# A change to a kernel

A Trainium2 kernel in Tile. Each change is traced through the code before it is run; then its result is given, and at the end why.

## The inputs

From the reference program:

~~~python
D_MODEL = 1024
BATCH = 1
SEQ = 128
DEPTH = 2
DEC_BATCH = 1
DEC_SEQ = 512
PAST_LEN = 128
GRID_W = 64
N_MIXERS = 4
GROUP_WIDTH = D_MODEL // N_MIXERS
HEAD_DIM = 64
N_HEADS = GROUP_WIDTH // HEAD_DIM
WIN_KV_HEADS = 2
WIN_GROUPS = N_HEADS // WIN_KV_HEADS
WINDOW = 128
WIN_BLOCK = 128
Q_BLOCK = 128
DIFF_DIM = HEAD_DIM // 2
REC_CHUNK = 16
FFN_HIDDEN = ((8 * D_MODEL // 3 + 255) // 256) * 256
ROPE_BASE = 10000.0
EPS = 1e-6
MASK_VALUE = -1e30
SPLIT_SIZES = ((GROUP_WIDTH,) * 4
               + (GROUP_WIDTH, WIN_KV_HEADS * HEAD_DIM, WIN_KV_HEADS * HEAD_DIM)
               + (GROUP_WIDTH,) * 3
               + (GROUP_WIDTH,) * 5)
IN_WIDTH = sum(SPLIT_SIZES)
SPLIT_POINTS = tuple(int(s) for s in np.cumsum(SPLIT_SIZES)[:-1])
kernel_name = 'hybrid_prefix_diffusion_step'
F32 = jnp.float32
~~~

The reference program's inputs, by name, type and shape:

~~~text
x_prompt: float32 [1, 128, 1024]
x_sample: float32 [1, 512, 1024]
state_ret: float32 [1, 2, 2, 4, 64, 64]
cache_win_k: float32 [1, 2, 2, 128, 64]
cache_win_v: float32 [1, 2, 2, 128, 64]
cache_diff_k: float32 [1, 2, 4, 2, 128, 32]
cache_diff_v: float32 [1, 2, 4, 128, 64]
state_hgrn: float32 [1, 2, 2, 4, 64, 64]
c: float32 [1, 1024]
c_ctx: float32 [1024]
norm1_g: float32 [2, 1024]
norm2_g: float32 [2, 1024]
w_ada: float32 [2, 1024, 6144]
b_ada: float32 [2, 6144]
w_in: float32 [2, 1024, 3584]
ret_decay: float32 [2, 2, 4]
ret_norm_g: float32 [2, 256]
win_q_norm: float32 [2, 64]
win_k_norm: float32 [2, 64]
win_sink: float32 [2, 4]
diff_q_norm: float32 [2, 32]
diff_k_norm: float32 [2, 32]
diff_lambda: float32 [2, 4, 32]
diff_norm_g: float32 [2, 256]
hgrn_lb_logits: float32 [2, 2, 256]
hgrn_norm_g: float32 [2, 256]
w_out: float32 [2, 1024, 1024]
w_ffn_in: float32 [2, 1024, 5632]
w_ffn_out: float32 [2, 2816, 1024]
~~~

## The kernel

This version passes the check below. Parts that the changes do not touch are left out, as marked.

~~~python
# ... lines 1 to 5 stand in the diff
from concourse import mybir
from concourse._compat import with_exitstack
F32 = mybir.dt.float32
F32R = mybir.dt.float32r
U8 = mybir.dt.uint8
AF = mybir.ActivationFunctionType
ALU = mybir.AluOpType
AX = mybir.AxisListType
P = 128
DM = 1024
KT = DM // P
DEPTH = 2
CTX = 128
LAT = 512
TOK = CTX + LAT
HALF = TOK // 2
HD = 64
# ... lines 23 to 27 left out
MIXERS = dict(H0="0A", H1="1B", R0="2C", R1="3D", D0="4E", D1="5F", W="6G")
# ... lines 29 to 35 left out
OUT_ORDER = (6, 7, 0, 1, 4, 5, 2, 3)
OUT_K = (HGR0, HGR0 + 1, RET0, RET0 + 1, DIF0, DIF0 + 1, WIN0, WIN0 + 1)
TABLE = {AF.Exp: "natural_log_exp_and_others", AF.Ln: "natural_log_exp_and_others",
# ... lines 39 to 45 stand in the diff
    left = {letters[0]: list(IN_TILES[m]) for m, letters in MIXERS.items()}
    return [left[c].pop(0) for c in SCHEDULE[l] if c in left]
class Weave:
    def __init__(self, slots):
        self.slots = dict(slots)
# ... lines 51 to 57 left out
    def give(self, **held):
        for t, n in held.items():
            self.slots[t] += n
# ... lines 61 to 67 left out
    def run(self, schedule, jobs):
        for name in schedule:
            if name in jobs:
                need, fn = jobs[name].pop(0)
                self.take(need)
                fn()
            else:
                self.step(name)
        assert not self.chains and not any(jobs.values()), (self.chains, jobs)
@with_exitstack
def hybrid_step(ctx: ExitStack, tc: tile.TileContext, i, o):
    nc = tc.nc
    PSUM = bass.MemoryType.PSUM
    cst = ctx.enter_context(tc.tile_pool(name="cst", bufs=1))
    lay = ctx.enter_context(tc.tile_pool(name="lay", bufs=1))
    big = ctx.enter_context(tc.tile_pool(name="big", bufs=1))
    wp = ctx.enter_context(tc.tile_pool(name="wp", bufs=3))
    dr = ctx.enter_context(tc.tile_pool(name="dr", bufs=1, space=bass.MemoryType.DRAM))
    wk = ctx.enter_context(tc.tile_pool(name="wk", bufs=1))
# ... lines 87 to 96 stand in the diff
        return t
    def ps_acc():
        return psp.tile([P, 512], F32, tag="acc", name="acc", bufs=2)
    def ps_s():
        return psp.tile([P, 2, 512], F32, tag="S", name="S", bufs=2)
    def ps_t():
        return psp.tile([P, 512], F32, tag="T", name="T", bufs=1)
    def ps_o():
        return psp.tile([P, 512], F32, tag="O", name="O", bufs=1)
    def pair(tag, bufs, dt=F32):
        return wk.tile([P, 2, TOK], dt, tag=tag, name=tag, bufs=bufs)
    def landing():
        t = wk.tile([P, TOK + KEYS], F32, tag="land", name="land", bufs=2)
        return t[:, 0:TOK], t[:, TOK:]
    def one(tag, bufs, cols=TOK, dt=F32):
        return wk.tile([P, cols], dt, tag=tag, name=tag, bufs=bufs)
    def t512(cols=LAT):
        return one("t512", 3, cols)
    def spare():
        return big.tile([P, 2, TOK], F32, tag="hT", name="hT", bufs=8)
# ... lines 117 to 135 stand in the diff
    cT = cst.tile([P, KT, 32], F32, name="cT")
    G.memset(cT, 0.0)
    craw = cst.tile([P, KT, 2], F32, name="craw")
    DMA.dma_start(out=craw, in_=i["cond"])
    act(cT[:, :, 0:2], craw, AF.Silu)
# ... lines 141 to 148 left out
    ident = load_const("ident", [P, P])
# ... lines 150 to 174 left out
    def raw_tile():
        return wp.tile([P, KT, P], F32, tag="raw", name="raw", bufs=2)
    def load_w(src, nk):
        raw = raw_tile()
# ... lines 179 to 185 stand in the diff
        while len(loaded) < min(len(queue), n):
            loaded.append(load_w(*queue[len(loaded)]))
    def next_w():
# ... lines 189 to 191 left out
        w, loaded[j] = loaded[j], None
        return w, queue[j][1]
    def dense_half(w, k0, xs_, evac, hf, ps):
# ... lines 195 to 203 stand in the diff
        big_ps = ps_s() if wide else None
        for hf in range(2):
            dense_half(w, 0, xs_[:nk], evac, hf, (big_ps[:, hf] if wide else ps_acc())[:, 0:HALF])
    def dense_by_half(xs_, evac, norm, x=None):
        ws = [next_w()[0] for _ in range(2)]
        for hf in range(2):
            for n in range(KT):
                dense_half(ws[n // 4], 2 * (n % 4), xs_, evac(n), hf, ps_acc()[:, 0:HALF])
                if norm:
                    norm.add(n, hf, x)
# ... lines 214 to 219 left out
                norm.shift(hf)
    biases = [None]
    def ada(l, r, mod, room, keep):
# ... lines 223 to 230 stand in the diff
        def step(k):
            if k == 0 and not keep:
                load(0)
# ... lines 234 to 237 left out
            raw = box.pop(k)
            if k == 0 and r == 1:
                biases[0] = load_lay(l, "b_ada", [P, 6, KT])
            if k == 0:
                box["sum"] = wk.tile([P, 256], F32, tag="ada", name="ada", bufs=1)
# ... lines 243 to 248 left out
            else:
# ... lines 250 to 253 left out
                else:
                    V.tensor_tensor(out=sb, in0=sb, in1=ps[:, 0:256], op=ALU.add)
            if k == KT - 1:
                if r == 2:
                    weave.give(g1=1)
                tr = t512()[:, 0:256]
                V.transpose(out=tr, in_=sb)
                V.tensor_tensor(out=mod[:, r], in0=tr.rearrange("p (b c) -> p b c", c=32)[:, :, 0:2],
                                in1=biases[0][:, r, :, None].to_broadcast([P, KT, 2]), op=ALU.add)
        return [lambda k=k: step(k) for k in range(KT)]
    def mod_scale(mod, r, g):
        sc = lay.tile([P, KT, 2], F32, tag=f"sc{r}", name=f"sc{r}", bufs=1)
# ... lines 266 to 291 stand in the diff
        S.activation(t, y, AF.Square, scale=math.sqrt(0.5 / n))
        V.scalar_tensor_tensor(out=t, in0=ps, scalar=EPS * n, in1=t, op0=ALU.add, op1=ALU.mult)
        V.scalar_tensor_tensor(out=y, in0=t, scalar=-1.5, in1=y, op0=ALU.add, op1=ALU.mult)
    def new_h():
        return [big.tile([P, 2, TOK], F32R, tag="hT", name="hT", bufs=8) for _ in range(KT)]
    class Norm:
        CUTS = ((0, 0, CTX), (1, CTX, HALF)), ((1, HALF, TOK),)
        def __init__(self, sc, mod, r_sh, hs):
            self.sc, self.mod, self.r_sh, self.hs = sc, mod, r_sh, hs
            self.sums = [None, None]
            self.count = [0, 0]
            self.y = [None, None]
        def add(self, k, hf, x):
            sl = slice(hf * HALF, (hf + 1) * HALF)
# ... lines 306 to 310 left out
            sq = t512()[:, 0:HALF] if j > 1 else a
# ... lines 312 to 322 left out
        def scale(self, hf, x):
            if hf == 0:
                self.ts = [pair("h_QK", 2) for _ in range(2)] + [pair("h_at", 1), pair("h_XY", 1)]
            for k in range(KT):
                for c, a, b in self.CUTS[hf]:
                    V.scalar_tensor_tensor(out=self.ts[k // 2][:, k % 2, a:b], in0=x[k][:, a:b],
                                           scalar=self.sc[:, k, c:c + 1],
                                           in1=self.y[hf][:, a - hf * HALF:b - hf * HALF],
                                           op0=ALU.mult, op1=ALU.mult)
        def shift(self, hf):
            for k in range(KT):
                h, t = self.hs[k], self.ts[k // 2][:, k % 2]
                for c, a, b in self.CUTS[hf]:
                    sh = self.mod[:, self.r_sh, k, c:c + 1]
                    S.activation(h[:, 0, a:b], t[:, a:b], AF.Identity, bias=sh)
# ... lines 338 to 351 stand in the diff
        V.tensor_tensor(out=m[:, 1], in0=ob, in1=r32(m[:, 0]), op=ALU.subtract)
        return m
    def to_tok(src):
# ... lines 355 to 362 stand in the diff
        half = 16 >> (ti // 2)
# ... lines 364 to 371 stand in the diff
        G.tensor_tensor(out=t[:, 1], in0=src, in1=r32(t[:, 0]), op=ALU.subtract)
        return t
    def q_parts(src):
        return parts(src, "st", 4, TOK)
# ... lines 376 to 390 stand in the diff
        t = one("n_sq", 2)
        act(t, g, AF.Sigmoid)
        G.tensor_tensor(out=g, in0=g, in1=t, op=ALU.mult)
    def hgrn(l, hp, lb, gain, ms):
# ... lines 395 to 397 left out
        jobs = [lambda j=j, d=d: in_tile(copy_to(d))
                for j, d in enumerate((q, PR[:, 0], PR[:, 1], vraw, gate))]
        return jobs, lambda: hgrn_chain(l, hp, qg, PR, vraw, lb, gain, ms)
    H_LAND = dict(h_qg=1, h_PR=1, vraw=1)
    def hgrn_chain(l, hp, qg, PR, vraw, lb, gain, ms):
        q, gate = qg[:, 0], qg[:, 1]
        yield dict(vtok=1, h_kk=1, h_XY=1, h_at=1)
        vtok = to_tok(vraw)
        weave.give(vraw=1)
# ... lines 407 to 409 left out
        yield dict(n_sq=1)
        silu_gate(gate)
        weave.give(n_sq=1)
        act(XY, PR, AF.Sigmoid)
        act(kk, PR, AF.Sigmoid, scale=-1.0)
        for d in range(2):
            lbv, omv = lb[:, d, hp, 0:1], lb[:, d, hp, 1:2]
            V.tensor_scalar(out=XY[:, d], in0=XY[:, d], scalar1=omv, scalar2=lbv, op0=ALU.mult, op1=ALU.add)
            V.tensor_scalar(out=kk[:, d], in0=kk[:, d], scalar1=omv, scalar2=None, op0=ALU.mult)
        V.tensor_scalar(out=PR, in0=XY, scalar1=1e-30, scalar2=LN_LO, op0=ALU.max, op1=ALU.min)
        V.tensor_scalar(out=XY, in0=XY, scalar1=LN_LO, scalar2=None, op0=ALU.max)
        act(XY, XY, AF.Ln)
        act(PR, PR, AF.Ln, scale=1.0 / LN_LO)
        V.tensor_tensor(out=PR, in0=PR, in1=XY, op=ALU.add)
        Pf, Rb = PR[:, 0], PR[:, 1]
        Xf, Yb = XY[:, 0], XY[:, 1]
        kF, kB = kk[:, 0], kk[:, 1]
        at = pair("h_at", 1).rearrange("p a (c t) -> p a c t", t=P)
        def scores(K, Q, li):
# ... lines 429 to 439 stand in the diff
                    for a in range(2):
                        V.copy_predicated(at[:, a, c0:c1], lmask[:, li, None, :].to_broadcast([P, n, P]),
                                          ps[:, a, 0:n * P].rearrange("p (n t) -> p n t", t=P))
        yield dict(h_QK=1)
        qk = pair("h_QK", 2)
        G.tensor_tensor(out=qk[:, 1], in0=kF, in1=kB, op=ALU.add)
        scores(qk[:, 1], q, None)
        weave.give(h_QK=1)
        for li, h in enumerate(LEVELS):
            yield dict(h_QK=1)
# ... lines 450 to 452 left out
            Q, K = qk[:, 0], qk[:, 1]
# ... lines 454 to 487 left out
        yield dict(h_QK=2)
        KE = pair("h_QK", 2)
        act(KE, XY, AF.Exp)
        V.tensor_tensor(out=KE, in0=KE, in1=kk, op=ALU.mult)
        QE = pair("h_QK", 2)
# ... lines 493 to 495 left out
        st = [dict(), dict()]
        for d in range(2):
            yield dict(O=1)
            s0 = wk.tile([P, HD], F32, tag=f"h_s{d}", name=f"h_s{d}", bufs=4)
            DMA.dma_start(out=s0, in_=i["s_hgrn"][l, d, hp])
            order = (1, 2, 3, 4) if d == 0 else (4, 3, 2, 1)
            st[d][order[0]] = s0
            for n_, c in enumerate((0,) + order[:3]):
# ... lines 504 to 507 left out
                pu = ps_o()
# ... lines 509 to 511 left out
                for a in range(2):
                    r = slice(64 * a, 64 * a + 64)
                    if c == 0:
                        S.copy(sn[r], pu[r, r])
                    else:
                        V.scalar_tensor_tensor(out=sn[r], in0=st[d][c][r], scalar=decv[r, d, c:c + 1], in1=pu[r, r],
                                               op0=ALU.mult, op1=ALU.add)
                if c == 0:
                    DMA.dma_start(out=o["s_hgrn"][l, d, hp], in_=sn)
                else:
                    st[d][order[n_]] = sn
            weave.give(O=1)
# ... lines 524 to 540 stand in the diff
        S.copy(ob[:, CTX:TOK], po_l)
        yield
        yield from finish_mix(ob, gain[:, hp:hp + 1], gate)
        weave.give(h_qg=1, h_PR=1, h_kk=1, h_XY=1, h_at=1, vtok=1)
        yield dict(hT=1)
        ms[HGR0 + hp] = split_mix(ob)
        weave.give(mH=1, **{f"x{HGR0 + hp}": 1})
    def retention(l, rp, ra, gain, ms):
        (q, k), gate, vraw = landing(), x_tile(R_GATE[rp]), one("vraw", 1)
        k = k[:, 0:TOK]
        jobs = [lambda: in_tile(copy_to(q)),
                lambda: in_tile(lambda hf, sl, ps: S.mul(k[:, sl], ps, HD ** -0.5)),
# ... lines 553 to 556 left out
    def ret_chain(l, rp, q, k, gate, vraw, ra, gain, ms):
        hr = [slice(64 * a, 64 * a + 64) for a in range(2)]
        apply_rope(k[:, CTX:TOK], 0)
        apply_rope(q[:, CTX:TOK], 0)
        yield dict(n_sq=1)
        silu_gate(gate)
        weave.give(n_sq=1)
        yield dict(vtok=1)
        vtok = to_tok(vraw)
        weave.give(vraw=1)
        yield dict(st=1, kst=1)
        K, Q = k_parts(k), q_parts(q)
        yield
        ps = ps_t()
        tp(ps[:, 0:P], k[:, 0:P], ident)
        kgs = []
        for d in range(2):
            kg = wk.tile([P, P], F32, tag="ktok", name="ktok", bufs=2)
            for a in range(2):
# ... lines 576 to 583 stand in the diff
        DMA.dma_start(out=o["s_ret"][l, rp], in_=so)
        qx = {f"x{WIN0}": 1, f"x{WIN0 + 1}": 1}
        yield qx
        s0 = wk.tile([P, 2, HD], F32, tag="r_s0", name="r_s0", bufs=1)
        DMA.dma_start(out=s0, in_=i["s_ret"][l, rp])
        t = t512()
        G.iota(t, pattern=[[1, LAT]], base=1, channel_multiplier=0, allow_small_or_imprecise_dtypes=True)
        qes = []
        for d in range(2):
            qe = x_tile(WIN0 + d)[:, 0:LAT]
            act(qe, t, AF.Exp, scale=ra["sc"][:, rp, d:d + 1], bias=ra["bi"][:, rp, d:d + 1])
            V.tensor_tensor(out=qe, in0=qe, in1=q[:, CTX:TOK], op=ALU.mult)
            qes.append(qe)
        weave.give(land=1)
        tzs = []
        for a in range(2):
# ... lines 600 to 602 left out
            G.iota(tz, pattern=[[1, DELTA_W]], base=-384, channel_multiplier=-1, allow_small_or_imprecise_dtypes=True)
            for c0 in (0, DELTA_W // 2):
                te = t512()[:, 0:DELTA_W // 2]
                tc_ = tz[:, c0:c0 + DELTA_W // 2]
                V.tensor_scalar(out=te, in0=tc_, scalar1=ra["hn"][:, 0, h:h + 1], scalar2=None, op0=ALU.mult)
                V.scalar_tensor_tensor(out=tc_, in0=tc_, scalar=ra["hp"][:, 1, h:h + 1], in1=te,
                                       op0=ALU.mult, op1=ALU.min)
            act(tz, tz, AF.Exp)
            G.tensor_tensor(out=tz[:, 384:384 + P], in0=tz[:, 384:384 + P], in1=ident, op=ALU.add)
            tzs.append(tz)
# ... lines 613 to 621 stand in the diff
            c = slice(CTX + s * P, CTX + (s + 1) * P) if s < 4 else slice(0, CTX)
            qs = slice(CTX, TOK) if s < 4 else slice(0, CTX)
            w = LAT if s < 4 else CTX
            j0 = 384 - s * P if s < 4 else 384
            ps = ps_s()
            scores([ps[:, a] for a in range(2)], slice(0, w), K, c, Q, qs, hr)
            ats = []
            for a in range(2):
                at = t512()
                V.tensor_tensor(out=at[:, 0:w], in0=ps[:, a, 0:w], in1=tzs[a][:, j0:j0 + w], op=ALU.mult)
                ats.append(at)
# ... lines 633 to 640 stand in the diff
        weave.give(vtok=1, **{f"x{R_GATE[rp]}": 1})
        yield dict(hT=1)
        ms[RET0 + rp] = split_mix(ob)
        weave.give(mR=1)
    def diff(l, dp, dg, neglam, gain, ms):
        (q, k), vraw = landing(), one("vraw", 1)
        jobs = [lambda: in_tile(copy_to(q)), lambda: in_tile(copy_to(k)), lambda: in_tile(copy_to(vraw))]
        return jobs, lambda: diff_chain(l, dp, q, k, vraw, dg, neglam, gain, ms)
    D_LAND = dict(land=1, vraw=1)
    def diff_chain(l, dp, q, k, vraw, dg, neglam, gain, ms):
        DMA.dma_start(out=o["dv"][l, dp], in_=vraw[:, 0:CTX])
        DMA.dma_start(out=k[:, TOK:KEYS], in_=i["c_dk"][l, dp])
        yield dict(vc=1, vtok=1)
        vtok = to_tok(vraw)
        weave.give(vraw=1)
        vc = wk.tile([P, P], F32, tag="vc", name="vc", bufs=3)
# ... lines 657 to 663 left out
        yield dict(st=1, kst=1)
        K, Q = k_parts(k), q_parts(q)
        weave.give(land=1)
        scale = 32 ** -0.5
        held = {"st": 1, "kst": 1, f"x{DIF0 + dp}": 1}
        more = {} if dp else {"tz": 2, f"x{WIN0}": 1, f"x{WIN0 + 1}": 1}
        held.update(more)
        yield {f"x{DIF0 + dp}": 1, **more}
        ob = x_tile(DIF0 + dp)
        def soft(qt, a):
            nk = 1 if qt == 0 else 5
            if dp:
                pp = spare()
                pp = [pp[:, m] for m in range(2)]
            elif a:
                pp = [one("tz", 2, TOK) for m in range(2)]
            else:
                pp = [x_tile(WIN0 + m) for m in range(2)]
            ss = small(2, "d_ss")
            W = nk * P
            hw = P if qt == 0 else HALF
# ... lines 685 to 693 stand in the diff
                V.tensor_reduce(out=m1, in_=ps[:, 0:nh, 0:hw], axis=AX.XY, op=ALU.max)
                V.tensor_scalar(out=nb, in0=m1, scalar1=-scale, scalar2=None, op0=ALU.mult)
# ... lines 696 to 734 stand in the diff
            if dp:
                weave.give(hT=2)
        yield from finish_mix(ob, gain[:, dp:dp + 1], None)
        weave.give(vc=1, vtok=1, **held)
        yield dict(hT=1)
        ms[DIF0 + dp] = split_mix(ob)
        weave.give(mD=1)
    def window(l, wg, sink, ms):
        kv, qq = landing(), landing()
        dst = (kv[1], kv[0], qq[0], qq[1])
        jobs = [lambda d=d: in_tile(copy_to(d)) for d in dst]
        return jobs, lambda: win_chain(l, *dst, wg, sink, ms)
    W_LAND = dict(land=2)
    def win_chain(l, k, v, q0, q1, wg, sink, ms):
        DMA.dma_start(out=o["wv"][l], in_=v[:, 0:CTX])
        DMA.dma_start(out=k[:, TOK:KEYS], in_=i["c_wk"][l])
        yield dict(vc=1, vtok=1)
        vc = wk.tile([P, P], F32, tag="vc", name="vc", bufs=3)
        DMA.dma_start(out=vc, in_=i["c_wv"][l])
        vtok = to_tok(v)
# ... lines 755 to 757 left out
        yield dict(kst=1)
        K = k_parts(k)
        weave.give(land=1)
        Qs = []
        for q in (q0, q1):
# ... lines 763 to 765 left out
            Qs.append(q_parts(q[:, 0:TOK]))
        weave.give(land=1)
        held = {"st": 2, "kst": 1, f"x{WIN0}": 1, f"x{WIN0 + 1}": 1}
        yield {f"x{WIN0}": 1, f"x{WIN0 + 1}": 1}
        heads = [slice(64 * g, 64 * g + 64) for g in range(2)]
# ... lines 771 to 774 left out
                (((3 * P, 3 * P, 0),), (0, None), ("t3", "t4", "c")))
        obs = [x_tile(WIN0 + g) for g in range(2)]
        def soft(t, qt):
# ... lines 778 to 786 stand in the diff
                    V.tensor_tensor(out=blk, in0=blk, in1=wmask[:, e:e + 1].to_broadcast([P, 2, P]), op=ALU.add)
            m = small(2, "w_m")
            V.tensor_reduce(out=m, in_=ps[:, :, 0:W], axis=AX.X, op=ALU.max)
            nb, es, ss = small(2, "w_nb"), small(2, "w_es"), small(2, "w_ss")
            hh = slice(2 * t, 2 * t + 2)
            V.scalar_tensor_tensor(out=nb, in0=m, scalar=-HD ** -0.5, in1=sink[:, 1, hh], op0=ALU.mult, op1=ALU.min)
            V.tensor_tensor(out=es, in0=nb, in1=sink[:, 0, hh], op=ALU.add)
            pp = spare()
            for u in range(2):
                act(pp[:, u, 0:W], ps[:, u, 0:W], AF.Exp, scale=HD ** -0.5, bias=nb[:, u:u + 1],
                             accum_out=ss[:, u:u + 1])
            act(es, es, AF.Exp)
            V.tensor_tensor(out=ss, in0=ss, in1=es, op=ALU.add)
            V.reciprocal(ss, ss)
            for u in range(2):
                V.tensor_scalar(out=pp[:, u, 0:W], in0=pp[:, u, 0:W], scalar1=ss[:, u:u + 1], scalar2=None,
                                op0=ALU.mult)
            return pp
        def turn(qt, pp):
            n = len(plan[qt][2])
# ... lines 807 to 814 stand in the diff
            return pts
        def pv(t, qt, pts):
# ... lines 817 to 826 stand in the diff
            for qt in range(5):
                yield dict(hT=1)
                pp = soft(g, qt)
                yield
                pts = turn(qt, pp)
                yield dict(O=1)
                pv(g, qt, pts)
                weave.give(hT=1, O=1)
            ms[WIN0 + g] = obs[g]
            left[0] -= 1
            if not left[0]:
                weave.give(vc=1, vtok=1, **held)
# ... lines 839 to 851 left out
    def layer_scalars(l):
# ... lines 853 to 858 left out
        for nm, src, shp in (("dd", rdd, [P, 2, 2]), ("hp", rdh, [P, 2, NH])):
# ... lines 860 to 868 left out
        V.tensor_scalar(out=hn, in0=ra["hp"], scalar1=-1.0, scalar2=None, op0=ALU.mult)
# ... lines 870 to 878 left out
        V.tensor_scalar(out=sk[:, 1], in0=skr, scalar1=-1.0, scalar2=None, op0=ALU.mult)
# ... lines 880 to 882 left out
        V.tensor_tensor(out=dlp, in0=dlv[:, :, 0], in1=dlv[:, :, 1], op=ALU.mult)
        dls = lay.tile([P, 4], F32, tag="dls", name="dls", bufs=1)
        V.tensor_reduce(out=dls[:, 0:2], in_=dlp, axis=AX.X, op=ALU.add)
        act(dls[:, 0:2], dls[:, 0:2], AF.Exp)
        V.tensor_tensor(out=dls[:, 2:3], in0=dls[:, 1:2], in1=dls[:, 0:1], op=ALU.subtract)
        V.tensor_scalar(out=dls[:, 3:4], in0=dls[:, 2:3], scalar1=-lam_init, scalar2=None, op0=ALU.add)
        neglam = dls[:, 3:4]
        dgn = lay.tile([P, 2], F32, tag="dgn", name="dgn", bufs=1)
        V.tensor_scalar(out=dgn, in0=gains[:, 2:4], scalar1=1.0 - lam_init, scalar2=None, op0=ALU.mult)
# ... lines 892 to 895 left out
    for hf in range(2):
        for k in range(KT):
            norm.add(k, hf, x)
# ... lines 899 to 901 left out
    for f in ada(0, 1, mod, room("st", 4), True):
# ... lines 903 to 905 left out
    for hf in range(2):
        norm.scale(hf, x)
    prefetch(2)
    for f in ada(0, 0, mod, room("st", 4), True):
# ... lines 910 to 917 stand in the diff
    lmf = pair("h_QK", 2).rearrange("p u t -> p (u t)")[:, 0:len(LEVELS) * P].rearrange("p (l t) -> p l t", t=P)
    DMA.dma_start(out=lmf, in_=i["lmask"])
    G.tensor_copy(lmask, lmf)
    pcol = load_const("pcol", [P, 2])
# ... lines 922 to 924 left out
    V.tensor_tensor(out=lmx, in0=lbl[:, 0], in1=lbl[:, 1], op=ALU.max)
    V.tensor_tensor(out=lbl, in0=lbl, in1=lmx[:, None, :].to_broadcast([P, DEPTH, 4]), op=ALU.subtract)
    act(lbl, lbl, AF.Exp)
    V.tensor_tensor(out=lmx, in0=lbl[:, 0], in1=lbl[:, 1], op=ALU.add)
    V.reciprocal(lmx, lmx)
    V.tensor_tensor(out=lbl, in0=lbl, in1=lmx[:, None, :].to_broadcast([P, DEPTH, 4]), op=ALU.mult)
    lba = cst.tile([P, DEPTH, 4, 2], F32, name="lba")
    V.tensor_tensor(out=lba[:, 0, :, 0], in0=lbl[:, 0], in1=lbl[:, 0], op=ALU.subtract)
    V.tensor_tensor(out=lmx, in0=lbl[:, 0], in1=lbl[:, 1], op=ALU.add)
    V.tensor_tensor(out=lba[:, 1, :, 0], in0=lmx, in1=lbl[:, 1], op=ALU.subtract)
    V.tensor_scalar(out=lba[:, :, :, 1], in0=lba[:, :, :, 0], scalar1=-1.0, scalar2=1.0, op0=ALU.mult, op1=ALU.add)
    small_l = layer_scalars(0)
    for l in range(DEPTH):
        gains, qkg, ra, sk, neglam, dgn = small_l
# ... lines 939 to 980 left out
        def out_part(m, n0, per, k0, hf):
            if hf == 0:
                box["w"] = next_w()[0]
            nk = KT // per
# ... lines 985 to 1014 left out
        weave.take(dict(hT=1))
        weave.slots["hT"] = 0
        weave.give(x0=1, x1=1, x6=1, x7=1, h_kk=1, land=1)
# ... lines 1018 to 1048 left out
        for hf in range(2):
            sl = slice(hf * HALF, (hf + 1) * HALF)
            for k in range(KT):
                DMA.dma_start(out=(o["yT"] if l == DEPTH - 1 else xs)[k][:, sl], in_=x[k][:, sl])
        if l + 1 < DEPTH:
            mod = mod_n
def _tables():
    f = np.float32
    t = {}
# ... lines 1058 to 1065 stand in the diff
    for base, half in ((0, 16), (2, 8)):
        inv = (np.float32(10000.0) ** (-np.arange(half, dtype=f) / f(half))).astype(f)
        for p in range(P):
            ax, h, k = (p // (2 * half)) % 2, (p // half) % 2, p % half
            ang = ((row if ax == 0 else col) * inv[k]).astype(f).astype(np.float64)
            rope[p, base] = np.cos(ang)
            rope[p, base + 1] = np.sin(ang) * (-1.0 if h == 0 else 1.0)
    t["rope"] = rope
    j, c = np.arange(P)[:, None], np.arange(P)[None, :]
    big = f(-1e30)
    L = np.where(c >= j, f(0), big).astype(f)
    R = np.where(c <= j, f(0), big).astype(f)
# ... lines 1078 to 1084 left out
def _layout(a):
    L = DEPTH
# ... lines 1087 to 1093 left out
    heads = np.array([0, 2, 1, 3])
    wq = (heads[:, None] * HD + np.arange(HD)).reshape(-1)
    cols = np.arange(3584)
# ... lines 1097 to 1101 left out
    rows = np.arange(DM)
    rows[WIN0 * P:WIN0 * P + 256] = WIN0 * P + wq
    wo = a["w_out"][:, rows].reshape(L, KT, P, KT, P)[:, list(OUT_K)].transpose(0, 3, 2, 1, 4)
    for nm, k0, k1 in (("w_oa", 0, 4), ("w_ob", 4, 6), ("w_oc", 6, 8)):
        per = KT // (k1 - k0)
# ... lines 1107 to 1131 left out
def _unlayout(r):
    L = DEPTH
    y = np.ascontiguousarray(r["yT"].reshape(DM, TOK).T)
    s_ret = r["s_ret"].transpose(0, 3, 1, 2, 4).reshape(L, 2, NH, 64, 64)
    wk = r["wk"].reshape(L, 2, 64, P).transpose(0, 1, 3, 2)
# ... lines 1137 to 1140 left out
    return tuple(np.ascontiguousarray(v) for v in out)
def kernel(**inputs):
# ... lines 1143 to 1146 left out
    ins = {k: nc.dram_tensor(f"in_{k}", v.shape, mybir.dt.from_np(v.dtype), kind="ExternalInput").ap()
# ... lines 1148 to 1153 left out
~~~

## The check

Each version is built for the chip and then run in the instruction-level simulator with its race detector on. The run must end, and the outputs must be finite and agree with the reference within bounds. A version can fail by a data race, a semaphore race, a deadlock, NaN or inf, wrong values, a read of memory that it has not written, or a refusal by the build. The simulator fills memory that was never written with NaN and refuses most reads of bytes that still belong to an earlier tile. Tile gives a tile its slot at its first write; tiles of one tag take their slots in the order in which the code first writes them, while other ready work may be reordered; a deadlock over slots is found when the kernel is built.

## Change 1, to the kernel above

~~~diff
--- before.py
+++ after.py
@@ -1,5 +1,5 @@
 import math
-from contextlib import ExitStack
+from contextlib import ExitStack, contextmanager
 import numpy as np
 import concourse.bass as bass
 import concourse.tile as tile
@@ -39,7 +39,7 @@
          AF.Silu: "silu_and_others", AF.Sigmoid: "sigmoid_and_others"}
 HID_TAGS = (("h_qg", 1), ("h_kk", 1), ("h_PR", 1), ("h_XY", 1), ("land", 2), ("land", 2), ("st", 4), ("st", 4))
 SLOTS = dict(h_qg=1, h_PR=1, h_kk=1, h_XY=1, h_at=1, vraw=1, vtok=3, h_QK=2, O=1, land=2, st=4, kst=2, tz=2, vc=3,
-             hT=0, n_sq=2, diag=3, mH=0, mR=0, g1=0, mD=0, x0=1, x1=1, x2=1, x3=1, x4=1, x5=1, x6=1, x7=1)
+             hT=0, n_sq=2, mH=0, mR=0, g1=0, mD=0, x0=1, x1=1, x2=1, x3=1, x4=1, x5=1, x6=1, x7=1)
 IN_TILES = dict(H0=(18, 20, 22, 24, 26), H1=(19, 21, 23, 25, 27), R0=(0, 2, 4, 6), R1=(1, 3, 5, 7),
                 D0=(12, 14, 16), D1=(13, 15, 17), W=(10, 11, 8, 9))
 def in_order(l):
@@ -87,10 +87,34 @@
     psp = ctx.enter_context(tc.tile_pool(name="psp", bufs=1, space=PSUM))
     V, S, G, T, DMA = nc.vector, nc.scalar, nc.gpsimd, nc.tensor, nc.sync
     weave = Weave(SLOTS)
+    run_ = {"on": False, "last": None}
+    def in_run(fn):
+        if not run_["on"]:
+            return fn()
+        if run_["last"] is None:
+            run_["last"] = fn()
+            return run_["last"]
+        with tc.high_priority():
+            e = fn()
+        no_sync(e, run_["last"])
+        run_["last"] = e
+        return e
+    @contextmanager
+    def run():
+        if run_["on"]:
+            yield
+            return
+        run_.update(on=True, last=None)
+        yield
+        run_.update(on=False, last=None)
+    def no_sync(inst, other, reason="issue order"):
+        tc.add_manual_dep(inst.ins, other.ins.name,
+                          mybir.DependencyInfo(mybir.DependencyClass.NoSync, mybir.DependencyReason.DATA),
+                          reason=reason)
     def mm(out, lhsT, rhs, start=True, stop=True):
-        T.matmul(out, lhsT=lhsT, rhs=rhs, start=start, stop=stop)
+        return in_run(lambda: T.matmul(out, lhsT=lhsT, rhs=rhs, start=start, stop=stop))
     def tp(out, in_, idn):
-        T.transpose(out, in_, idn)
+        return in_run(lambda: T.transpose(out, in_, idn))
     def load_const(name, shape, dt=F32):
         t = cst.tile(shape, dt, name=name)
         DMA.dma_start(out=t, in_=i[name])
@@ -117,19 +141,15 @@
     def small(cols, tag, bufs=4):
         return wk.tile([P, cols], F32, tag=tag, name=tag, bufs=bufs)
     table = {"kind": None, "seen": [], "open": None}
-    def after(inst, other):
-        tc.add_manual_dep(inst.ins, other.ins.name,
-                          mybir.DependencyInfo(mybir.DependencyClass.NoSync, mybir.DependencyReason.DATA),
-                          reason="activation table")
     def act(out, in_, func, **kw):
         kind = TABLE[func]
         if table["kind"] != kind:
             p = S.preload_act_table_set(kind)
             for e in table["seen"]:
-                after(p, e)
+                no_sync(p, e)
             table.update(kind=kind, seen=[], open=p)
         e = S.activation(out, in_, func, **kw)
-        after(e, table["open"])
+        no_sync(e, table["open"])
         table["seen"].append(e)
     def r32(ap):
         return ap.bitcast(F32)
@@ -179,7 +199,7 @@
         w = wp.tile([P, 2, KT, P], F32R, tag="w", name="w", bufs=3)
         DMA.dma_start(out=raw[:, 0:nk], in_=src)
         S.copy(w[:, 0, 0:nk], raw[:, 0:nk])
-        G.tensor_tensor(out=w[:, 1, 0:nk], in0=raw[:, 0:nk], in1=r32(w[:, 0, 0:nk]), op=ALU.subtract)
+        V.tensor_tensor(out=w[:, 1, 0:nk], in0=raw[:, 0:nk], in1=r32(w[:, 0, 0:nk]), op=ALU.subtract)
         return w
     state = {"used": 0}
     def prefetch(n):
@@ -195,9 +215,10 @@
         nk = len(xs_)
         sl = slice(hf * HALF, (hf + 1) * HALF)
         for k in range(nk):
-            mm(ps, w[:, 0, k0 + k], xs_[k][:, 0, sl], start=(k == 0), stop=False)
-            mm(ps, w[:, 0, k0 + k], xs_[k][:, 1, sl], start=False, stop=False)
-            mm(ps, w[:, 1, k0 + k], xs_[k][:, 0, sl], start=False, stop=(k == nk - 1))
+            with run():
+                mm(ps, w[:, 0, k0 + k], xs_[k][:, 0, sl], start=(k == 0), stop=False)
+                mm(ps, w[:, 0, k0 + k], xs_[k][:, 1, sl], start=False, stop=False)
+                mm(ps, w[:, 1, k0 + k], xs_[k][:, 0, sl], start=False, stop=(k == nk - 1))
         evac(hf, sl, ps)
     def dense(xs_, evac, wide=False):
         w, nk = next_w()
@@ -223,8 +244,9 @@
         box = {}
         def products(ps, raw, k, start, stop):
             view = raw.rearrange("p b (j q) -> p b j q", q=32)
-            for j in range(4):
-                mm(ps[32 * j:32 * j + 32, 0:256], cT[:, k, :], view[:, :, j, :], start=start, stop=stop)
+            with run():
+                for j in range(4):
+                    mm(ps[32 * j:32 * j + 32, 0:256], cT[:, k, :], view[:, :, j, :], start=start, stop=stop)
         def load(k):
             box[k] = room()
             DMA.dma_start(out=box[k], in_=i["w_ada"][l, r, k])
@@ -266,26 +288,26 @@
         V.tensor_scalar(out=sc, in0=mod[:, r], scalar1=-1.0, scalar2=-1.0, op0=ALU.mult, op1=ALU.add)
         V.tensor_tensor(out=sc, in0=sc, in1=g[:, :, None].to_broadcast([P, KT, 2]), op=ALU.mult)
         return sc
-    def block_norm(src, blk, n, apply):
-        nb = blk.shape[1]
-        w = P // nb
+    def block_norm(src, blk, spread, n, apply):
         yield dict(n_sq=1)
         sq = one("n_sq", 2)
         S.activation(sq, src, AF.Square)
-        sums = ps_t()[:, 0:5 * nb]
-        for c in range(5):
-            mm(sums[:, c * nb:(c + 1) * nb], sq[:, c * P:(c + 1) * P], blk)
-        y, t = small(20, "n_y4", 2)[:, 0:5 * nb], small(20, "n_t4", 2)[:, 0:5 * nb]
+        rows = [slice(64 * u, 64 * u + 64) for u in range(2)]
+        sums = ps_t()[:, 0:HALF]
+        with run():
+            for u in range(2):
+                mm(sums[rows[u]], blk, sq[:, u * HALF:(u + 1) * HALF])
+        y, t = sq[:, 0:HALF], sq[:, HALF:TOK]
         rstd(sums, y, t, n)
-        V.tensor_copy(sq.rearrange("p (c b w) -> p c b w", b=nb, w=w),
-                      y.rearrange("p (c b) -> p c b", b=nb)[:, :, :, None].to_broadcast([P, 5, nb, w]))
         yield
-        ps = ps_s().rearrange("p u t -> p (u t)")[:, 0:TOK]
-        for c in range(5):
-            cs = slice(c * P, (c + 1) * P)
-            mm(ps[:, cs], sq[:, cs], ident)
+        ps = ps_s()[:, :, 0:HALF]
+        with run():
+            for u in range(2):
+                mm(ps[:, u], spread[rows[u]], y[rows[u]])
         apply(ps)
         weave.give(n_sq=1)
+    def in_halves(t):
+        return t.rearrange("p (u t) -> p u t", u=2)
     def rstd(ps, y, t, n):
         act(y, ps, AF.Ln, scale=1.0 / n, bias=eps)
         act(y, y, AF.Exp, scale=-0.5)
@@ -338,14 +360,14 @@
                     V.scalar_tensor_tensor(out=h[:, 1, a:b], in0=t[:, a:b], scalar=sh, in1=r32(h[:, 0, a:b]),
                                            op0=ALU.add, op1=ALU.subtract)
     def qk_norm(raw, gain, blk, n):
-        return block_norm(raw, blk, n, lambda y: V.scalar_tensor_tensor(
-            out=raw, in0=raw, scalar=gain, in1=y, op0=ALU.mult, op1=ALU.mult))
+        return block_norm(raw, *blk, n, lambda y: V.scalar_tensor_tensor(
+            out=in_halves(raw), in0=in_halves(raw), scalar=gain, in1=y, op0=ALU.mult, op1=ALU.mult))
     def finish_mix(ob, gain, gate):
         def apply(y):
-            V.scalar_tensor_tensor(out=ob, in0=ob, scalar=gain, in1=y, op0=ALU.mult, op1=ALU.mult)
+            V.scalar_tensor_tensor(out=in_halves(ob), in0=in_halves(ob), scalar=gain, in1=y, op0=ALU.mult, op1=ALU.mult)
             if gate is not None:
                 V.tensor_tensor(out=ob, in0=ob, in1=gate, op=ALU.mult)
-        return block_norm(ob, blk64, HD, apply)
+        return block_norm(ob, *blk64, HD, apply)
     def split_mix(ob):
         m = big.tile([P, 2, TOK], F32R, tag="hT", name="hT", bufs=8)
         S.copy(m[:, 0], ob)
@@ -355,8 +377,9 @@
         dst = wk.tile([P, 5, P], F32, tag="vtok", name="vtok", bufs=3)
         for c0, c1 in ((0, 4), (4, 5)):
             ps = ps_t()
-            for c in range(c0, c1):
-                tp(ps[:, (c - c0) * P:(c - c0 + 1) * P], src[:, c * P:(c + 1) * P], ident)
+            with run():
+                for c in range(c0, c1):
+                    tp(ps[:, (c - c0) * P:(c - c0 + 1) * P], src[:, c * P:(c + 1) * P], ident)
             S.copy(dst[:, c0:c1], ps[:, 0:(c1 - c0) * P].rearrange("p (c f) -> p c f", f=P))
         return dst
     def apply_rope(lat, ti):
@@ -364,8 +387,8 @@
         sw = t512()
         V.stream_shuffle(sw, lat, mask=[p ^ half for p in range(32)])
         V.tensor_tensor(out=lat, in0=lat, in1=rope[:, ti], op=ALU.mult)
-        G.tensor_tensor(out=sw, in0=sw, in1=rope[:, ti + 1], op=ALU.mult)
-        G.tensor_tensor(out=lat, in0=lat, in1=sw, op=ALU.add)
+        V.tensor_tensor(out=sw, in0=sw, in1=rope[:, ti + 1], op=ALU.mult)
+        V.tensor_tensor(out=lat, in0=lat, in1=sw, op=ALU.add)
     def parts(src, tag, bufs, cols):
         t = wk.tile([P, 2, cols], F32R, tag=tag, name=tag, bufs=bufs)
         S.copy(t[:, 0], src)
@@ -376,15 +399,10 @@
     def k_parts(src):
         return parts(src, "kst", 2, src.shape[1])
     def scores(ps, cols, K, kc, Q, qc, rows):
-        for n, (kp, qp) in enumerate(((0, 0), (0, 1), (1, 0))):
-            for r, p in zip(rows, ps):
-                mm(p[:, cols], K[r, kp, kc], Q[r, qp, qc], start=(n == 0), stop=(n == 2))
-    def diag(col, n):
-        t = wk.tile([P, P], F32, tag="diag", name="diag", bufs=3)
-        (V, V)[n % 2].tensor_scalar(out=t, in0=ident, scalar1=col, scalar2=None, op0=ALU.mult)
-        return t
-    def dup(rows, times):
-        return rows.unsqueeze(0).to_broadcast([times] + list(rows.shape))
+        with run():
+            for n, (kp, qp) in enumerate(((0, 0), (0, 1), (1, 0))):
+                for r, p in reversed(list(zip(rows, ps))):
+                    mm(p[:, cols], K[r, kp, kc], Q[r, qp, qc], start=(n == 0), stop=(n == 2))
     def copy_to(dst):
         return lambda hf, sl, ps: S.copy(dst[:, sl], ps)
     def silu_gate(g):
@@ -429,11 +447,12 @@
             for c0, c1 in ((0, 4), (4, 5)):
                 ps = ps_s()
                 n = c1 - c0
-                for c in range(c0, c1):
-                    for a in range(2):
-                        r = slice(64 * a, 64 * a + 64)
-                        cs = slice(c * P, (c + 1) * P)
-                        mm(ps[:, a, (c - c0) * P:(c - c0 + 1) * P], K[r, cs], Q[r, cs])
+                with run():
+                    for c in range(c0, c1):
+                        for a in range(2):
+                            r = slice(64 * a, 64 * a + 64)
+                            cs = slice(c * P, (c + 1) * P)
+                            mm(ps[:, a, (c - c0) * P:(c - c0 + 1) * P], K[r, cs], Q[r, cs])
                 if li is None:
                     S.copy(at[:, :, c0:c1].rearrange("p a c t -> p a (c t)"), ps[:, :, 0:n * P])
                 else:
@@ -524,17 +543,18 @@
         yield {f"x{HGR0 + hp}": 1}
         po = ps_s()
         po_c, po_l = po[:, 0], po[:, 1]
-        for c in range(5):
-            for a in range(2):
-                r = slice(64 * a, 64 * a + 64)
-                dst = po_c[r, 0:P] if c == 0 else po_l[r, (c - 1) * P:c * P]
-                mm(dst, vtok[:, c, r], at[:, a, c], start=True, stop=(c == 0))
-            if c > 0:
-                for d in range(2):
-                    for a in range(2):
-                        r = slice(64 * a, 64 * a + 64)
-                        mm(po_l[r, (c - 1) * P:c * P], st[d][c][r], QE[r, d, c * P:(c + 1) * P],
-                           start=False, stop=(d == 1))
+        with run():
+            for c in range(5):
+                for a in range(2):
+                    r = slice(64 * a, 64 * a + 64)
+                    dst = po_c[r, 0:P] if c == 0 else po_l[r, (c - 1) * P:c * P]
+                    mm(dst, vtok[:, c, r], at[:, a, c], start=True, stop=(c == 0))
+                if c > 0:
+                    for d in range(2):
+                        for a in range(2):
+                            r = slice(64 * a, 64 * a + 64)
+                            mm(po_l[r, (c - 1) * P:c * P], st[d][c][r], QE[r, d, c * P:(c + 1) * P],
+                               start=False, stop=(d == 1))
         weave.give(h_QK=2)
         ob = x_tile(HGR0 + hp)
         S.copy(ob[:, 0:CTX], po_c[:, 0:P])
@@ -576,8 +596,9 @@
                 S.mul(kg[:, hr[a]], ps[:, hr[a]], ra["g"][:, d, 2 * rp + a:2 * rp + a + 1])
             kgs.append(kg)
         pu = ps_t()
-        for d in range(2):
-            mm(pu[:, d * P:(d + 1) * P], kgs[d], vtok[:, 0])
+        with run():
+            for d in (1, 0):
+                mm(pu[:, d * P:(d + 1) * P], kgs[d], vtok[:, 0])
         so = wk.tile([P, 2, HD], F32, tag="r_so", name="r_so", bufs=1)
         for a in range(2):
             S.copy(so[hr[a]], pu[hr[a], 0:2 * P].rearrange("p (d v) -> p d v", d=2)[:, :, hr[a]])
@@ -613,9 +634,10 @@
         yield dict(O=1)
         ob = x_tile(RET0 + rp)
         po = ps_o()
-        for d in range(2):
-            for a in range(2):
-                mm(po[hr[a]], s0[hr[a], d], qes[d][hr[a]], start=(d == 0), stop=False)
+        with run():
+            for d in range(2):
+                for a in range(2):
+                    mm(po[hr[a]], s0[hr[a], d], qes[d][hr[a]], start=(d == 0), stop=False)
         weave.give(**qx)
         for s in range(5):
             yield
@@ -633,8 +655,9 @@
             if s == 4:
                 S.copy(ob[:, CTX:TOK], po)
                 po = ps_o()
-            for a in range(2):
-                mm(po[hr[a], 0:w], vtok[:, (1 + s) % 5, hr[a]], ats[a][:, 0:w], start=(s == 4), stop=(s >= 3))
+            with run():
+                for a in (1, 0):
+                    mm(po[hr[a], 0:w], vtok[:, (1 + s) % 5, hr[a]], ats[a][:, 0:w], start=(s == 4), stop=(s >= 3))
         S.copy(ob[:, 0:CTX], po[:, 0:P])
         weave.give(O=1, st=1, kst=1, tz=2)
         yield from finish_mix(ob, gain[:, rp:rp + 1], gate)
@@ -685,9 +708,11 @@
             nh = 1 if qt == 0 else 2
             pss = [ps_s() for _ in range(2)]
             rows = [slice(32 * (2 * a + m), 32 * (2 * a + m) + 32) for m in range(2)]
-            for hf in range(nh):
-                c0 = 0 if qt == 0 else CTX + hf * HALF
-                scores([ps[:, hf] for ps in pss], slice(0, hw), Q, slice(qt * P, (qt + 1) * P), K, slice(c0, c0 + hw), rows)
+            with run():
+                for hf in range(nh):
+                    c0 = 0 if qt == 0 else CTX + hf * HALF
+                    scores([ps[:, hf] for ps in pss], slice(0, hw), Q, slice(qt * P, (qt + 1) * P),
+                           K, slice(c0, c0 + hw), rows)
             for m in range(2):
                 ps = pss[m]
                 m1, nb = small(1, "d_m1"), small(1, "d_nb")
@@ -696,39 +721,40 @@
                 act(pp[m][:, 0:W].rearrange("p (u t) -> p u t", u=nh), ps[:, 0:nh, 0:hw], AF.Exp, scale=scale, bias=nb, accum_out=ss[:, m:m + 1])
             rr = small(2, "d_rr")
             V.reciprocal(rr, ss)
-            V.scalar_tensor_tensor(out=rr[:, 1:2], in0=rr[:, 1:2], scalar=neglam, in1=ss[:, 0:1], op0=ALU.mult, op1=ALU.mult)
+            V.tensor_scalar(out=rr[:, 1:2], in0=rr[:, 1:2], scalar1=neglam, scalar2=None, op0=ALU.mult)
             p0, p1 = pp[0][:, 0:W], pp[1][:, 0:W]
-            V.scalar_tensor_tensor(out=p0, in0=p1, scalar=rr[:, 1:2], in1=p0, op0=ALU.mult, op1=ALU.add)
-            return pp, diag(rr[:, 0:1], 0)
+            S.mul(p1, p1, rr[:, 1:2])
+            V.scalar_tensor_tensor(out=p0, in0=p0, scalar=rr[:, 0:1], in1=p1, op0=ALU.mult, op1=ALU.add)
+            return pp
         def turn(qt, a, soft_):
             nk = 1 if qt == 0 else 5
-            pp, dg_ = soft_
-            p0, pt = pp
+            p0, pt = soft_
             for k0, k1 in (((0, 1),) if qt == 0 else ((0, 4), (4, 5))):
                 ps = ps_t()
-                for k in range(k0, k1):
-                    mm(ps[:, (k - k0) * P:(k - k0 + 1) * P], p0[:, k * P:(k + 1) * P], dg_)
+                with run():
+                    for k in range(k0, k1):
+                        tp(ps[:, (k - k0) * P:(k - k0 + 1) * P], p0[:, k * P:(k + 1) * P], ident)
                 S.copy(pt[:, k0 * P:k1 * P], ps[:, 0:(k1 - k0) * P])
             return pt
         def pv(qt, pts):
             nk = 1 if qt == 0 else 5
             po = ps_o()
-            for k in range(nk):
-                for a in range(2):
-                    r = slice(64 * a, 64 * a + 64)
-                    v = vtok[:, 0, r] if qt == 0 else vtok[:, 1 + k, r] if k < 4 else vc[:, r]
-                    mm(po[r, 0:P], v, pts[a][:, k * P:(k + 1) * P], start=(k == 0), stop=(k == nk - 1))
+            with run():
+                for k in reversed(range(nk)):
+                    for a in (1, 0):
+                        r = slice(64 * a, 64 * a + 64)
+                        v = vtok[:, 0, r] if qt == 0 else vtok[:, 1 + k, r] if k < 4 else vc[:, r]
+                        mm(po[r, 0:P], v, pts[a][:, k * P:(k + 1) * P], start=(k == nk - 1), stop=(k == 0))
             S.copy(ob[:, qt * P:(qt + 1) * P], po[:, 0:P])
         for qt in range(5):
             pps = []
             for a in range(2):
-                yield dict(hT=1, diag=1) if dp else dict(diag=1)
+                yield dict(hT=1) if dp else None
                 pps.append(soft(qt, a))
             pts = []
             for a in range(2):
                 yield
                 pts.append(turn(qt, a, pps[a]))
-                weave.give(diag=1)
             yield dict(O=1)
             pv(qt, pts)
             weave.give(O=1)
@@ -778,9 +804,10 @@
             keys, mk, vals = plan[qt]
             W = len(vals) * P
             ps = ps_s()
-            for k0, n, d0 in keys:
-                scores([ps[:, g] for g in range(2)], slice(d0, d0 + n), Qs[t], slice(qt * P, (qt + 1) * P),
-                       K, slice(k0, k0 + n), heads)
+            with run():
+                for k0, n, d0 in keys:
+                    scores([ps[:, g] for g in range(2)], slice(d0, d0 + n), Qs[t], slice(qt * P, (qt + 1) * P),
+                           K, slice(k0, k0 + n), heads)
             for e in range(2):
                 if mk[e] is not None:
                     blk = ps[:, :, mk[e] * P:(mk[e] + 1) * P]
@@ -807,8 +834,9 @@
             pts = []
             for u in range(2):
                 ps = ps_t()
-                for k in range(n):
-                    tp(ps[:, k * P:(k + 1) * P], pp[:, u, k * P:(k + 1) * P], ident)
+                with run():
+                    for k in range(n):
+                        tp(ps[:, k * P:(k + 1) * P], pp[:, u, k * P:(k + 1) * P], ident)
                 pt = pp[:, u, 0:n * P]
                 S.copy(pt, ps[:, 0:n * P])
                 pts.append(pt)
@@ -817,10 +845,11 @@
             vals = plan[qt][2]
             po = ps_o()
             n = len(vals)
-            for k in range(n):
-                for g in range(2):
-                    v = vc[:, heads[g]] if vals[k] == "c" else vtok[:, int(vals[k][1]), heads[g]]
-                    mm(po[heads[g], 0:P], v, pts[g][:, k * P:(k + 1) * P], start=(k == 0), stop=(k == n - 1))
+            with run():
+                for k in range(n):
+                    for g in (1, 0):
+                        v = vc[:, heads[g]] if vals[k] == "c" else vtok[:, int(vals[k][1]), heads[g]]
+                        mm(po[heads[g], 0:P], v, pts[g][:, k * P:(k + 1) * P], start=(k == 0), stop=(k == n - 1))
             S.copy(obs[t][:, qt * P:(qt + 1) * P], po[:, 0:P])
         left = [2]
         def group(g):
@@ -910,8 +939,8 @@
         f()
     for hf in range(2):
         norm.shift(hf)
-    blk64 = load_const("blk64", [P, 2])
-    blk32 = load_const("blk32", [P, 4])
+    blk64 = load_const("blk64", [P, 64]), load_const("spr64", [P, P])
+    blk32 = load_const("blk32", [P, 64]), load_const("spr32", [P, P])
     rope = load_const("rope", [P, 4, LAT])
     wmask = load_const("wmask", [P, 2, P])
     lmask = cst.tile([P, len(LEVELS), P], U8, name="lmask")
@@ -1058,8 +1087,9 @@
     t["ident"] = np.eye(P, dtype=f)
     t["ones"] = np.ones((P, P), f)
     p_ = np.arange(P)
-    t["blk64"] = (p_[:, None] // 64 == np.arange(2)).astype(f)
-    t["blk32"] = (p_[:, None] // 32 == np.arange(4)).astype(f)
+    for w in (64, 32):
+        t[f"blk{w}"] = (p_[:, None] // w == np.arange(64)).astype(f)
+        t[f"spr{w}"] = (p_[:, None] % 64 == p_ // w).astype(f)
     tok = np.arange(LAT)
     row, col = (tok // 64).astype(f), (tok % 64).astype(f)
     rope = np.zeros((P, 4, LAT), f)
~~~

### Trace

1. Hunks in order.
   - `contextmanager` is imported.
   - `diag=3` leaves `SLOTS`.
   - `in_run`, `run`, `no_sync` are new; `mm` and `tp` go through `in_run`.
   - `after` becomes `no_sync` in `act`.
   - `load_w`'s subtract moves from G to V.
   - `dense_half` and `products` are wrapped.
   - `block_norm` is rewritten: tag `T` one bank, tag `S` two banks, `n_sq`; tags `n_y4`/`n_t4` go.
   - `qk_norm` and `finish_mix` use 3-D views.
   - `to_tok` is wrapped, and two rope ops move to V.
   - `scores` is wrapped and its row order reversed; `diag` and `dup` are removed.
   - hgrn scores and output are wrapped.
   - Retention: `pu`, `po` wrapped, some orders reversed.
   - Diff: new scaling, transposes instead of diag products, reversed `pv`.
   - Window is wrapped, with `pv` heads reversed.
   - `blk64`/`blk32` become pairs, with new tables `spr64`/`spr32`.

2. Run mechanism. In `dense_half`, `k=0`: the first `mm` finds `last` None, calls `fn()` and stores it. The second is made under `tc.high_priority()` and gets `no_sync(e, run_["last"])`; the third is chained to the second. Exit sets `on=False, last=None`. Each edge runs from an older instruction to a newer one on the same engine, so the edges alone form no cycle. Nested use: diff `soft` opens `run()`, then `scores` opens it again; the inner one takes `if run_["on"]: yield; return`, so the chain continues. No `with run()` body holds a chain `yield`, so no other chain's products enter a run. `no_sync` is defined below `in_run` but is called only later. Both functions return the builder's result, whose `.ins` is already used for `S.activation`; `mm` has the same form.

3. Could a run cause a slot deadlock? A run that first writes two tiles of one tag is diff `soft`: `pss` has two `S` tiles, `bufs=2`. With `reversed`, the first product writes `pss[1]` and the second `pss[0]`. Slots are given at first write, in code order of the writes, so no later `S` tile gets in between. The earlier `S` tiles are released by readers that come before this run in the code. The readers of `pss` follow the run, and no member of the run needs them. Closed: two tiles need two slots, and every earlier holder finishes without this run.

4. `block_norm`, first half. `sq` is [128,640]. `rows` = 0:64 and 64:128; `sums` = [128,320] of one `T` bank (1280 bytes per partition). u=0: lhsT `blk` [128,64], rhs `sq[:,0:320]`, output partitions 0..63. u=1: rhs `sq[:,320:640]`, output partitions 64..127. Both have `start=True`. Does the second clear the first? The Trainium skill's PSUM page limits the cleared bits to the quadrants written, and nothing accumulates here. Both products use K=128, so they are not different row tiles. All 128 rows of `sums` are written.

5. Unused rows. `blk64[p,m] = (p//64 == m)` for m<64, so rows 2..63 sum to exactly 0; for w=32, rows 4..63 do. `rstd` then takes Ln of `eps`, positive, and Exp(-0.5·) near 1000. The Newton step gives t = EPS·n·(y²·0.5/n) = 0.5 and y·(0.5-1.5) = -1000. This is finite, so the zero in `spread` cannot make NaN from it. The sign of `y` stays negative, as in the old path, which used the same `rstd`.

6. Scratch overlap. `y` and `t` are the halves of `sq`. `y` overwrites `sq[:,0:320]`, which the u=0 product reads, and `t` overwrites the other half after u=1 reads it. Both writes also depend on reads of `sums`, written by those products, and the access history of one tile orders write after read. The tile stays held through `n_sq=1` until `apply`.

7. `block_norm`, second half. `ps` = [128,2,320] of an `S` tile. u=1: lhsT `spread[64:128]`, rhs `y[64:128]`, both starting at partition 64, K=64, output bank 1 of the pair. Is a bank shared by two row tiles? No: u=0 writes bank 0, u=1 bank 1. Values: `spr64[p,m] = (p%64 == m//64)`, so out[m,t] = y[64u + m//64, t]. For m=127, u=1 this reads row 65, the sum for group 1 of tokens 320..639. For w=32, m=127 reads row 64u+3. Correct.

8. `apply`: `in_halves(raw)` is [128,2,320] from 640 columns, with `ps` in the same shape. Only one tensor input is from PSUM, as the PSUM page requires. For `ob`, the following gate multiply is unchanged. `qk_norm` expands `*blk` into blk and spread, and `finish_mix` expands `*blk64`, matching the new signature. The calls to `qk_norm` are left out; their old `y` width of TOK fixes the raw width at 640.

9. Constants. `blk64` and `blk32` load [P,64] tables, and both `spr` names are made in `_tables` with shape [128,128]. Growth is 248+240+1024 = 1512 bytes per partition; removed diag is 3·512 = 1536, plus the small tags. Space does not grow. The lines turning tables into inputs are partly left out; the printed one iterates over names.

10. Engine moves. `load_w` on V writes F32R `w[:,1]` from two SBUF operands starting at partition 0. Rope: `sw*rope` then `lat+sw`, all on V, same data. The VectorE page says its DRAIN does not secure same-engine read-after-write; here Tile tracks those dependencies and emits the waits. V and S reach every operand.

11. Diff scaling. `rr = 1/ss`; `rr[:,1]` times `neglam`; `p1 *= rr1`; `p0 = p0*rr0 + p1`. Result p0/s0 + neglam·p1/s1. The old value was (p0 + p1·neglam·s0/s1)·(1/s0), the same. `turn` transposes `p0` with `ident`; for k=0..3 columns 0..511, then k=4 in a new `T` tile. `pt` is `pp[1]`, whose read by the scaling precedes the copy by tracking. The yield count is unchanged: `dict(hT=1)` or `None`, and a bare `yield` already gives None. No printed use of `diag` remains in weave dicts.

12. Reversed orders. Diff `pv`: nk=5 runs k=4..0, start at 4, stop at 0; qt=0 has k=0 for both. Heads occupy separate quadrants, so starts do not interfere. Retention `pu` d=1 then 0: single products in disjoint columns, so cleared bits lose nothing. Retention `po`: start only at s=4 on a fresh tile; earlier trips add to groups opened by the d=0 products. Window start/stop follow k with separate head quadrants. hgrn: the c=1 group ends before c=2 starts in its bank. In `scores`, the two heads write separate banks.

13. Weighing. The riskiest new access is the 64-row product reading `y[rows[u]]` and `spread[rows[u]]`: all rows are written and finite, and its outputs lie in separate banks. The remaining doubt is the scheduler's handling of prioritised runs, and unseen uses of `diag`, `dup` or `blk`. Printed lines show no fault, so the forecast is a pass.

Verdict before the run: it passes the check (chance of passing: 83 in 100).

### Result

The version passed the check. It also gave the right result on a Trainium2 chip.

## Why change 1 passed

A near version failed with a data race:

~~~text
PsumBankConflict: PSUM bank conflict (core 0): PE WRITE(S_2017) and the earlier PE WRITE(S_2017) both use PSUM bank 4, partitions 0-31, and nothing orders them: the earlier instruction is PE instruction #1032 and engine PE is only synchronized with PE instructions through #1007. PSUM collision: two Tensor Engine matmuls from different row tiles (stationary operands at SBUF partitions 0 and 32, tiling mode 32x128) write the same PSUM bank quadrant (partitions 0-127 and 0-127) without ordering. The PE array runs different row tiles of one tiling mode concurrently; on trn2 this is NRT error 1004 (PSUM_COLLISION) at 4 or more fp32 columns per matmul and silently wrong sums at 1-2 columns.
[cut]
~~~

From that version to this one (the hunks that bear on the fault; 7 others are left out):

~~~diff
--- before.py
+++ after.py
@@ -290,20 +290,19 @@
         return sc
     def block_norm(src, blk, spread, n, apply):
-        w = TOK // 4
         yield dict(n_sq=1)
         sq = one("n_sq", 2)
         S.activation(sq, src, AF.Square)
-        sums = ps_t()[:, 0:w]
+        rows = [slice(64 * u, 64 * u + 64) for u in range(2)]
+        sums = ps_t()[:, 0:HALF]
         with run():
-            for c in range(4):
-                mm(sums[32 * c:32 * c + 32], blk, sq[:, c * w:(c + 1) * w])
-        y, t = sq[:, 0:w], sq[:, w:2 * w]
+            for u in range(2):
+                mm(sums[rows[u]], blk, sq[:, u * HALF:(u + 1) * HALF])
+        y, t = sq[:, 0:HALF], sq[:, HALF:TOK]
         rstd(sums, y, t, n)
         yield
         ps = ps_s()[:, :, 0:HALF]
         with run():
-            for c in (0, 2, 1, 3):
-                r = slice(32 * c, 32 * c + 32)
-                mm(ps[:, c // 2, c % 2 * w:(c % 2 + 1) * w], spread[r], y[r])
+            for u in range(2):
+                mm(ps[:, u], spread[rows[u]], y[rows[u]])
         apply(ps)
         weave.give(n_sq=1)
@@ -948,6 +940,6 @@
     for hf in range(2):
         norm.shift(hf)
-    blk64 = load_const("blk64", [P, 32]), load_const("spr64", [P, P])
-    blk32 = load_const("blk32", [P, 32]), load_const("spr32", [P, P])
+    blk64 = load_const("blk64", [P, 64]), load_const("spr64", [P, P])
+    blk32 = load_const("blk32", [P, 64]), load_const("spr32", [P, P])
     rope = load_const("rope", [P, 4, LAT])
     wmask = load_const("wmask", [P, 2, P])
@@ -1097,6 +1089,6 @@
     p_ = np.arange(P)
     for w in (64, 32):
-        t[f"blk{w}"] = (p_[:, None] // w == np.arange(32)).astype(f)
-        t[f"spr{w}"] = (p_[:, None] % 32 == p_ // w).astype(f)
+        t[f"blk{w}"] = (p_[:, None] // w == np.arange(64)).astype(f)
+        t[f"spr{w}"] = (p_[:, None] % 64 == p_ // w).astype(f)
     tok = np.arange(LAT)
     row, col = (tok // 64).astype(f), (tok % 64).astype(f)
~~~

The riskiest new place is the second half of `block_norm`, where `mm(ps[:, u], spread[rows[u]], y[rows[u]])` uses only 64 rows for each product. `u=0` takes SBUF partitions 0 to 63 and `u=1` takes 64 to 127, so the two are different row tiles, which may run at once.

The PSUM page of the Trainium skill and the message both give the rule: two row tiles of one tiling mode must not write one bank quadrant unordered. Here `ps[:, u]` puts each row tile in its own half of an `S` tile `[P, 2, 512]` of fp32. Each half is 2048 bytes, one bank. Each bank receives one product, and `spread` selects `y` row 64u + m//w for output row m, w being 64 or 32.

The near version cut `y` into four 32-row groups and wrote `ps[:, c // 2, ...]` in the order `(0, 2, 1, 3)`. `c=0` (partition 0) and `c=1` (partition 32) both landed in half 0. The message names stationary operands at 0 and 32, mode 32x128, one bank of `S_2017`. The interposed `c=2` and the run's NoSync edges gave issue order only.

The first half is safe for another reason: both products read all 128 rows, so they are no row tiles, and they write different quadrants of the `T` bank.

The trace in hindsight. Step 7 decided it: it asked whether a bank is shared by two row tiles and closed that with bank 0 for `u=0` and bank 1 for `u=1`. Step 4 closed the first half with K=128 and separate output quadrants.



Recounted: 320 columns are 1280 bytes; the constants grow by 248+240+1024 = 1512 bytes against 1536 for `diag`; an unused row goes from 1000 to -1000, finite.

Steps 8 and 9 leaned in part on left-out lines, the `qk_norm` calls and the loading of tables. The pass settles these for this version, together with the doubt in step 13 about prioritised runs and unseen uses of `diag`, `dup` or `blk`. The chip result was given separately and was also right.

To carry over. When a change contracts over slices of the partitions, list for each matmul the start partition of its stationary operand and its output bank and quadrant. Unordered products from different row tiles of one tiling mode need different banks or quadrants, and issue order between them does not help.
